# A change to a kernel

A Trainium2 kernel in raw Bass. Each change is traced through the code before it is run; then its result is given, and at the end why.

## The inputs

From the reference program:

~~~python
D_MODEL = 1024
BATCH = 1
SEQ = 512
DEPTH = 1
DEC_BATCH = 8
DEC_SEQ = 1
PAST_LEN = 2048
PAGE_SIZE = 128
ATT_HEADS = 8
ATT_HEAD_DIM = 64
ATT_WIDTH = ATT_HEADS * ATT_HEAD_DIM
MOBA_BLOCK = 256
MOBA_TOPK = 3
ATT_QUERY_CHUNK = 64
M_HEADS = 4
M_WIDTH = D_MODEL
M_V_DIM = M_WIDTH // M_HEADS
M_QK_DIM = M_V_DIM // 2
M_QK_WIDTH = M_HEADS * M_QK_DIM
M_CONV = 4
M_CHUNK = 64
NORM_EPS = 1e-6
NEG_SCORE = -1e30
COLUMN_WIDTHS = (ATT_WIDTH, ATT_WIDTH, ATT_WIDTH, ATT_WIDTH, 2 * M_QK_WIDTH, M_WIDTH, M_WIDTH, M_WIDTH,
                 2 * M_HEADS, D_MODEL, D_MODEL)
kernel_name = "moba_mlstm_gated_parallel_decoder_step"
F32 = jnp.float32
_drawn_inputs = setup_inputs
def setup_inputs(seed: int = 0) -> dict:
    key = jax.random.key(seed)
    ks = jax.random.split(key, 24)
    n_pages = PAST_LEN // PAGE_SIZE
    n_phys = (DEC_BATCH * n_pages * 5) // 4
    d_in = sum(COLUMN_WIDTHS)
    def nrm(k, shape, s=1.0):
        return s * jax.random.normal(k, shape, F32)
    page_table = jax.random.permutation(ks[0], n_phys)[:DEC_BATCH * n_pages]
    page_table = page_table.reshape(DEC_BATCH, n_pages).astype(jnp.int32)
    b_if = jnp.concatenate([nrm(ks[1], (DEPTH, M_HEADS), 0.1),
                            jnp.linspace(3.0, 6.0, M_HEADS, dtype=F32)[None] + nrm(ks[2], (DEPTH, M_HEADS), 0.1)],
                           axis=-1)
    return {
        "x_prompt": nrm(ks[3], (BATCH, SEQ, D_MODEL)),
        "x_sample": nrm(ks[4], (DEC_BATCH, DEC_SEQ, D_MODEL)),
        "cache_k": nrm(ks[5], (DEPTH, n_phys, PAGE_SIZE, ATT_HEADS, ATT_HEAD_DIM)),
        "cache_v": nrm(ks[6], (DEPTH, n_phys, PAGE_SIZE, ATT_HEADS, ATT_HEAD_DIM)),
        "state_C": nrm(ks[7], (DEPTH, DEC_BATCH, M_HEADS, M_V_DIM, M_QK_DIM)),
        "state_n": nrm(ks[8], (DEPTH, DEC_BATCH, M_HEADS, M_QK_DIM)),
        "state_m": nrm(ks[9], (DEPTH, DEC_BATCH, M_HEADS), 0.5),
        "state_conv": nrm(ks[10], (DEPTH, DEC_BATCH, M_CONV - 1, 2 * M_QK_WIDTH)),
        "page_table": page_table,
        "c_prompt": nrm(ks[11], (BATCH, D_MODEL)),
        "c_sample": nrm(ks[12], (DEC_BATCH, D_MODEL)),
        "w_ada": nrm(ks[13], (DEPTH, D_MODEL, 3 * D_MODEL), 0.5 * D_MODEL ** -0.5),
        "b_ada": nrm(ks[14], (DEPTH, 3 * D_MODEL), 0.02),
        "norm_g": 1.0 + nrm(ks[15], (DEPTH, D_MODEL), 0.05),
        "w_in": nrm(ks[16], (DEPTH, D_MODEL, d_in), D_MODEL ** -0.5),
        "b_if": b_if,
        "w_conv": nrm(ks[17], (DEPTH, M_CONV, 2 * M_QK_WIDTH), M_CONV ** -0.5),
        "b_conv": nrm(ks[18], (DEPTH, 2 * M_QK_WIDTH), 0.02),
        "m_norm_g": 1.0 + nrm(ks[19], (DEPTH, M_WIDTH), 0.05),
        "w_att": nrm(ks[20], (DEPTH, ATT_WIDTH, D_MODEL), ATT_WIDTH ** -0.5),
        "w_mlstm": nrm(ks[21], (DEPTH, M_WIDTH, D_MODEL), M_WIDTH ** -0.5),
        "w_out": nrm(ks[22], (DEPTH, D_MODEL, D_MODEL), D_MODEL ** -0.5),
        "final_g": 1.0 + nrm(ks[23], (D_MODEL,), 0.05),
    }
def setup_inputs(seed=0):
    import zlib
    import numpy as np
    out = dict(_drawn_inputs(seed))
    spreads = {}
    factors = {'cache_k': 8.0, 'cache_v': 8.0, 'm_norm_g': 8.0}
    for name, (base, spread) in spreads.items():
        noise = np.random.default_rng([zlib.crc32(name.encode()), seed]).standard_normal(out[name].shape)
        drawn = base * np.exp(spread * noise) if base else spread * noise
        out[name] = __import__('jax').numpy.asarray(drawn.astype(out[name].dtype))
    for name, factor in factors.items():
        out[name] = (out[name] * factor).astype(out[name].dtype)
    return out
~~~

## The kernel

This version passes the check below. Parts that the changes do not touch are left out, as marked.

~~~python
from contextlib import ExitStack
import concourse.bass as bass
from concourse import mybir
ALU = mybir.AluOpType
ACT = mybir.ActivationFunctionType
F32 = mybir.dt.float32
F32R = mybir.dt.float32r
I32 = mybir.dt.int32
AX = mybir.AxisListType.X
P = 128
D = 1024
KT = D // P
T = 512
TT = T // P
B = 8
NT = T + B
HALF = NT // 2
AH, DH = 8, 64
AW = AH * DH
PAIRS = AW // P
MH, MQ, MV = 4, 128, 256
# ... lines 22 to 27 left out
KSCALE = MQ ** -0.5
CQ, CK, CV, CZ = 0, 512, 1024, 1536
CMQK, CMV, CMO, CMZ = 2048, 3072, 4096, 5120
# ... lines 31 to 38 stand in the diff
V_G, V_MG, V_BC, V_WC, V_BA = 0, 8, 16, 24, 56
V_ROWS = V_BA + 24
class Chain:
    def __init__(self, eng, sem):
        self.eng, self.sem, self.base, self.k = eng, sem, 0, 0
    def __call__(self, ins):
        ins.then_inc(self.sem, 1)
# ... lines 46 to 50 left out
    def end(self, trips):
        assert self.k == self.per, (self.k, self.per)
        self.base, self.k = self.start + trips * self.per, 0
def decoder_step(nc, I, O):
# ... lines 55 to 58 left out
    w_att = I["w_att"][0].rearrange("(k p) n -> p k n", p=P)
    w_ml = I["w_mlstm"][0].rearrange("(k p) n -> p k n", p=P)
    w_out = I["w_out"][0].rearrange("(k p) n -> p k n", p=P)
    pages_k = I["cache_k"][0].rearrange("n t h d -> t n (h d)")
    pages_v = I["cache_v"][0].rearrange("n t h d -> t n (h d)")
    state_c = I["state_C"][0].rearrange("b h (u v) d -> v b (h u) d", v=P)
    new_c = O["C_s"][0].rearrange("b h (u v) d -> v b (h u) d", v=P)
    n_phys = I["cache_k"].shape[1]
    with ExitStack() as ctx:
# ... lines 68 to 70 left out
        def sem(name):
            assert name not in names
            names.add(name)
            return ctx.enter_context(nc.semaphore(name))
        ps = ctx.enter_context(nc.psum_tensor("ps", [P, 8, 512], F32))
        def zps(slot):
            return ps[:, 2 * slot:2 * slot + 2, 0:HALF]
        def halves(ap):
            return ap.rearrange("p (a n) -> p a n", a=2)
        ident = sb("ident", [P, P])
        ones = sb("ones", [P, P])
        cmask = sb("cmask", [P, P])
        upper = sb("upper", [P, P])
        rowsel = sb("rowsel", [B, B + 2, P])
# ... lines 85 to 92 left out
        hH = sb("hH", [P, KT, NT], F32R)
        hL = sb("hL", [P, KT, NT], F32R)
        hS = sb("hS", [P, KT, B])
        wraw = sb("wraw", [P, 4, KT, P])
        wH = sb("wH", [P, 2, KT, P], F32R)
        wL = sb("wL", [P, 2, KT, P], F32R)
        with nc.sbuf_tensor("sb_gated", [P, 6240], F32) as gated:
            pass
        ymT = gated[:, 0:4160].rearrange("p (k n) -> p k n", k=KT)
        yaT = gated[:, 4160:6240].rearrange("p (k n) -> p k n", k=PAIRS)
        uH = sb("uH", [P, KT, NT], F32R)
# ... lines 104 to 114 left out
        yaH = sb("yaH", [P, PAIRS, NT], F32R)
        yaL = sb("yaL", [P, PAIRS, NT], F32R)
        uL = sb("uL", [P, KT, NT], F32R)
        sb("arenaA_rest", [P, 10240 - 8320])
        arenaB = sb("arenaB", [P, 11900])
        used = [0]
        def work(n, shape=None, **kw):
            ap = arenaB[:, used[0]:used[0] + n]
            used[0] += n
            assert used[0] <= 11900, used
            return ap.rearrange(shape, **kw) if shape else ap
# ... lines 126 to 131 left out
        used[0] = 0
        qT = work(NT)
        kT = work(NT)
        vT = work(NT)
# ... lines 136 to 140 left out
        used[0] = 0
# ... lines 142 to 154 left out
        selm = work(P)[0:MH, :]
        used[0] = 0
        sga = work(KT * NT, "p (k n) -> p k n", k=KT)
        sgm = work(KT * NT, "p (k n) -> p k n", k=KT)
# ... lines 159 to 167 stand in the diff
        xN = work(TT * D, "p (j n) -> p j n", j=TT)
        yO = work(D)
        xs2 = work(D)[0:B, :]
        fg = work(D)
# ... lines 172 to 186 left out
        scr = sb("scr", [P, 1536])
# ... lines 188 to 202 left out
        cmpB = scr[0:B, 512:1024].rearrange("p (h n m) -> p h n m", h=AH, n=NBLK)
        pen = sb("pen", [B, AH * NBLK])
        pend = scr[0:B, 1024:1536].rearrange("p (b n) -> p b n", b=B)
        mxA = sb("mxA", [P, B * AH])
# ... lines 207 to 213 stand in the diff
        vS = sb("vS", [P, KT, B])
        wsc = sb("wsc", [P, TT])
        dl = sb("dl", [P, 4, TT])
        ssm = sb("ssm", [P, TT])
        kqN = sb("kqN", [B, 2 * AW])
# ... lines 219 to 222 left out
        abc = sb("abc", [P, B, 2 * MH])
        rbc = sb("rbc", [P, B, MH])
        dgS = sb("dgS", [B, B, 2 * MH])
        Cq = sb("Cq", [P, KT, B])
        sqS = sb("sqS", [P, KT, B])
        rmsS = sb("rmsS", [P, MH, B])
        ld_c, ld_vec, ld_small, ld_x, ld_xs = (sem(n) for n in ("ld_c", "ld_vec", "ld_small", "ld_x", "ld_xs"))
        ld_st, ld_n, ld_fin, ld_xo = (sem(n) for n in ("ld_st", "ld_n", "ld_fin", "ld_xo"))
# ... lines 231 to 233 left out
        ld_C = [sem(f"ld_C{i}") for i in range(2)]
        hi_done = sem("hi_done")
        lo_done = sem("lo_done")
        z_done = sem("z_done")
        z_free = sem("z_free")
# ... lines 239 to 252 left out
        sel_pe, sel_dve, sel_act = sem("sel_pe"), sem("sel_dve"), sem("sel_act")
        vsum_rdy, ys_mm, ys_ev, selm_rdy, mb_mm, w_exp, w_rdy, mlast_rdy, wsc_rdy = (
            sem(n) for n in ("vsum_rdy", "ys_mm", "ys_ev", "selm_rdy", "mb_mm", "w_exp", "w_rdy", "mlast_rdy", "wsc_rdy"))
        cv_rdy, sg_rdy, qk_rdy, st_mm, vt_mm, vt_ev, mpt_rdy, kt_mm, kw_rdy = (
            sem(n) for n in ("cv_rdy", "sg_rdy", "qk_rdy", "st_mm", "vt_mm", "vt_ev", "mpt_rdy", "kt_mm", "kw_rdy"))
        pv_mm, hn_ev, rs1_rdy, rs2_rdy, hn_rdy, cc_mm, c_ev, ht_mm, ym_done, v_one = (
            sem(n) for n in ("pv_mm", "hn_ev", "rs1_rdy", "rs2_rdy", "hn_rdy", "cc_mm", "c_ev", "ht_mm", "ym_done", "v_one"))
# ... lines 260 to 267 stand in the diff
            sem(n) for n in ("st_k", "st_v", "st_misc", "st_pre", "st_c", "st_C", "st_y"))
        dve_chain, act_chain, pool_chain = sem("dve_chain"), sem("act_chain"), sem("pool_chain")
# ... lines 270 to 272 left out
        def _(sp):
            def tile(j, n, src):
                sp.wait_ge(lo_done, n + 1)
                sp.dma_start(wraw[:, j % 4, 0:src.shape[1], :], src).then_inc(ld_w[j % 4], 16)
# ... lines 277 to 304 left out
            sp.wait_ge(ld_small, 64)
            def att_tile(j, t):
                return w_in[:, :, bass.ds(t * P + (CQ, CK, CV, CZ)[j], P)]
            def ml_tile(j, h):
                col, by = ((CMQK, MQ), (CMQK + MH * MQ, MQ), (CMV, MV), (CMV + P, MV), (CMO, MV), (CMO + P, MV),
                           (CMZ, MV), (CMZ + P, MV))[j]
# ... lines 311 to 320 stand in the diff
            def attention(t, following, tt_):
                n = T_ATT + 4 * t + 4
                tile(0, n, following(0, tt_))
# ... lines 324 to 343 left out
                    step(pages_v, s, 8 + s // 4 + 1, 4 * s)
# ... lines 345 to 372 stand in the diff
            sp.wait_ge(y_rdy, TT + 1)
            sp.dma_start(O["y_p"].rearrange("o (j p) d -> p (o j) d", p=P), xN).then_inc(st_y, 16)
            sp.dma_start(O["y_s"].rearrange("b o d -> (b o) d"), xs2).then_inc(st_y, 16)
            sp.wait_ge(st_y, 32)
        @block.tensor
        def _(pe):
            mm = nc.tensor.matmul
            tr = nc.tensor.transpose
            def ztile(j, n, xH, xL, ks=KT, part_ready=None):
                pe.wait_ge(lo_done, n + 5)
                pe.wait_ge(z_free, n + 1)
                s = j % 2
                for k in range(ks):
                    if part_ready:
                        pe.wait_ge(part_ready, 2 + k + 1)
                    for w, xs_ in ((wH, (xH, xL)), (wL, (xH,))):
                        for x in xs_:
                            for a in range(2):
                                last = mm(ps[:, 2 * s + a, 0:HALF], w[:, s, k, :], x[:, k, a * HALF:(a + 1) * HALF],
                                          start=(k == 0 and w is wH and x is xH), stop=(k == ks - 1 and w is wL))
                last.then_inc(z_done, 1)
# ... lines 394 to 486 left out
            def attention(t, before):
# ... lines 488 to 496 left out
                    pv(1).then_inc(pv_done, 1)
# ... lines 498 to 508 stand in the diff
                for j in range(TT):
                    last = tr(ps[:, 7, j * P:(j + 1) * P], vT[:, j * P:(j + 1) * P], ident[:, :])
# ... lines 511 to 622 left out
            mm(ps[:, 4, 128:192], ones[0:B * AH, :], dg64[:, :], start=True, stop=True).then_inc(sel_pe, 1)
            ztile(5, T_ML + 5, hH, hL)
            pe.wait_ge(sel_dve, 7)
            mm(ps[:, 4, 256:320], ones[:, :], mxA[:, :], start=True, stop=True).then_inc(sel_pe, 1)
            pe.wait_ge(sel_act, 2)
            pe.wait_ge(sel_dve, 8)
# ... lines 629 to 634 stand in the diff
            pe.wait_ge(sam_dve, 1)
            mm(ps[:, 7, 0:64], ones[0:B, :], dgS[:, :, :].rearrange("p b n -> p (b n)"), start=True, stop=True)\
                .then_inc(sam_pe, 1)
# ... lines 638 to 673 stand in the diff
                for i in range(TT):
                    tr(ps[:, 4 + 2 * s, i * P:(i + 1) * P], oT[:, s, i * P:(i + 1) * P], ident[:, :])
                tr(ps[0:B, 5 + 2 * s, 0:P], oT[:, s, T:NT], ident[:, :]).then_inc(ot_mm, 1)
# ... lines 677 to 684 left out
        @block.scalar
# ... lines 686 to 695 stand in the diff
                    ins = f(halves(dst), zps(j % 2), func)
                ins.then_inc(z_free, 1)
            act.sem_inc(z_free, 2)
            act.sem_inc(pt_ev, 1)
            act.sem_inc(hn_ev, 1)
            act.sem_inc(c_ev, 1)
# ... lines 702 to 747 left out
            def weights(e, t):
                act.wait_ge(smx, 2 * t + e + 1)
                for q, b, c in ((3, 4, 0), (2, 5, 0), (0, 5, 384), (1, 6, 0)):
                    last = f(prA[:, e, q, 0:(q + 1) * P], ps[:, b, c:c + (q + 1) * P], ACT.Exp,
                             bias=nmx[:, e, q:q + 1], scale=SCALE, accum_out=rsum[:, e, q:q + 1])
                last.then_inc(sexp, 1)
# ... lines 754 to 764 left out
            def attention(t, before):
                n, quad = T_ATT + 4 * t, t
                high(2, n + 2, quad)
                leave(0, n, (qT, ACT.Copy))
                if before:
                    turned(1, t - 1)
# ... lines 771 to 783 stand in the diff
                f(vN, ps[:, 7, :].rearrange("p (j n) -> p j n", j=TT), ACT.Copy).then_inc(vn_ev, 1)
# ... lines 785 to 821 left out
            def sums_leave(h):
                act.wait_ge(ys_mm, h)
                f(yaS[:, :, bass.ds(2 * h - 2, 2)].rearrange("p c e -> p e c"),
                  ps[:, 6, 0:2 * PAIRS].rearrange("p (e c) -> p e c", e=2), ACT.Copy).then_inc(ys_ev, 1)
# ... lines 826 to 832 left out
            def mlstm(h, first):
                n, quad = T_ML + 8 * h, T_ML // 4 + 2 * h
# ... lines 835 to 872 left out
                f(cout[0:1, 2 * P:3 * P], ps[0:1, 7, 2 * P:3 * P], ACT.Copy).then_inc(c_ev, 1)
                act.wait_ge(c_ev, h + 2)
                act.dma_start(O["C_p"][0, 0].rearrange("h (u v) d -> v (h u) d", v=P)[:, bass.ds(2 * h, 2), :],
                              cout[:, 0:2 * P].rearrange("p (u d) -> p u d", u=2)).then_inc(st_c, 16)
                act.dma_start(O["n_p"][0, 0][bass.ds(h, 1), :], cout[0:1, 2 * P:3 * P]).then_inc(st_c, 16)
# ... lines 878 to 887 stand in the diff
            f(preN.rearrange("p (a n) -> p a n", a=2), ps[0:11, 4:6, :], ACT.Copy).then_inc(sam_act, 1)
# ... lines 889 to 926 stand in the diff
                if j < 6:
                    high(j + 2, n + 2, (n + 2) // 4)
                if j >= 2:
                    act.wait_ge(ot_mm, j - 1)
                else:
                    act.wait_ge(u_lo, 2 + KT)
# ... lines 933 to 945 left out
            act.wait_ge(st_C, 16 + 16 * B)
        @block.gpsimd
        def _(pool):
            chain = Chain(pool, pool_chain)
            tt = nc.gpsimd.tensor_tensor
            def fill(ap, value, pattern, mult, op, other, base=0):
# ... lines 952 to 960 stand in the diff
            pool.sem_inc(u_lo, 2)
            chain(fill(ident[:, :], 0.0, [[-1, P]], 1, ALU.not_equal, 1.0))
            nc.gpsimd.memset(ones[:, :], 1.0)
# ... lines 964 to 973 left out
            tt(wifL[:, :, :], wif[:, :, :], wifH[:, :, :].bitcast(F32), ALU.subtract).then_inc(if_lo, 1)
            for j in range(TT):
                pool.wait_ge(h_hi, j + 1)
                tok = slice(j * P, (j + 1) * P)
                tt(hL[:, :, tok], htmp[:, j % 2], hH[:, :, tok].bitcast(F32), ALU.subtract).then_inc(h_lo, 1)
# ... lines 979 to 985 stand in the diff
                four = page[:, s % 4, :].rearrange("p (g n) -> p g n", g=STEP_PAGES)
                tt(four, four, qbc[:, s // 4:s // 4 + 1, :].broadcast_to([P, STEP_PAGES, AW]), ALU.mult)\
                    .then_inc(pool_mult, 1)
            def attention(t, before):
# ... lines 990 to 1003 stand in the diff
            def causal_weights(h):
# ... lines 1005 to 1007 left out
            def value_step(s, h):
                pool.wait_ge(ld_page[s % 4], 64 * (8 + 2 * h + s // 4 + 1))
                heads = page[:, s % 4, :].rearrange("p (g n) -> p g n", n=DH)
# ... lines 1011 to 1034 stand in the diff
                n = T_ML + 8 * h
# ... lines 1036 to 1072 stand in the diff
            v = nc.vector
            tt = v.tensor_tensor
            def over(ap, n):
                return ap.unsqueeze(len(ap.shape)).broadcast_to(list(ap.shape) + [n])
            dve.sem_inc(ya_done, 1)
            dve.sem_inc(ym_done, 1)
# ... lines 1079 to 1155 left out
            def key_step(s, t):
                if s in (3, 5, 7):
                    dve.wait_ge(pool_mult, 3 * t + (s - 3) // 2 + 1)
                else:
                    dve.wait_ge(ld_page[s % 4], 64 * (2 * t + s // 4 + 1))
                    dve.wait_ge(qbc_rdy, 2 * t + s // 4 + 1)
                    four = page[:, s % 4, :].rearrange("p (g n) -> p g n", g=STEP_PAGES)
                    chain(tt(four, four, qbc[:, s // 4:s // 4 + 1, :].broadcast_to([P, STEP_PAGES, AW]), ALU.mult))
                v.tensor_reduce(score[:, bass.ds((8 * t + s) * 32, 32)],
                                page[:, s % 4, :].rearrange("p (g n) -> p g n", n=DH), AX, ALU.add)\
                    .then_inc(page_free[s % 4], 1)
            def next_selector(e, t):
                dve.wait_ge(qbc_mm, 2 * t + e + 1)
                v.tensor_copy(selc[0:B, e, :], rowsel[:, bass.ds(2 * t + e + 2, 1), :].rearrange("p o n -> p (o n)"))\
# ... lines 1170 to 1176 stand in the diff
                ya = yaT[:, bass.ds(t, 1), 0:T].rearrange("p o n -> p (o n)")
                tt(ya, ya, ps[:, 7, :], ALU.mult).then_inc(ya_done, 1)
            def attention(t, before):
                n = T_ATT + 4 * t
                if before:
                    finish(t - 1)
# ... lines 1183 to 1192 stand in the diff
                    v.tensor_copy(qkvS[:, i, bass.ds(t, 1), :].rearrange("p o n -> p (o n)"), src[:, T:NT])
                causal_max(1, t)
                next_selector(1, t)
                key_step(1, t)
            for e in range(2):
                v.tensor_copy(selc[0:B, e, :], rowsel[:, e, :]).then_inc(selc_rdy, 1)
# ... lines 1199 to 1204 left out
            def convolve(e, h):
# ... lines 1206 to 1215 left out
                last.then_inc(cv_rdy, 1)
                v.tensor_copy(preS[:, bass.ds(h + MH * e, 1), :].rearrange("p o n -> p (o n)"), pre[:, e, T:T + 11])
# ... lines 1218 to 1224 stand in the diff
            dve.wait_ge(sel_dve, 1)
            dve.sem_inc(sel_dve, 1)
            dve.wait_ge(st_k, 16 * (1 + PAIRS))
            dve.wait_ge(st_v, 16 * (1 + PAIRS))
# ... lines 1229 to 1390 left out
            chain(tt(tS[:, :, :], tS[:, :, :], yaS[:, :, :], ALU.add))
# ... lines 1392 to 1443 stand in the diff
            dve.wait_ge(ld_xo, 48)
# ... lines 1445 to 1484 left out
~~~

## The check

Each version is built for the chip and then run in the instruction-level simulator with its race detector on. The run must end, and the outputs must be finite and agree with the reference within bounds. A version can fail by a data race, a semaphore race, a deadlock, NaN or inf, wrong values, a read of memory that it has not written, or a refusal by the build. The simulator fills memory that was never written with NaN and refuses most reads of bytes that still belong to an earlier tile.

## Change 1, to the kernel above

~~~diff
--- before.py
+++ after.py
@@ -31,8 +31,9 @@
 CIF, CGA, CGM = 6144, 6152, 7176
 T_ATT, T_ML = 0, 16
 T_GATE = T_ML + 32
-T_COMB = T_GATE + 16
-T_OUT = T_COMB + 16
+T_WA = T_GATE + 16
+T_WM = T_WA + 8
+T_OUT = T_WM + 8
 T_ALL = T_OUT + 8
 STEP_PAGES = 4
 KV_SLOTS = 4
@@ -159,9 +160,6 @@
         cS = work(2 * D, "p (s n) -> p s n", s=2)
         cW = work(D)
         selg = work(2 * P, "p (s n) -> p s n", s=2)
-        used[0] = 2 * KT * NT
-        utmp = work(2 * NT, "p (s n) -> p s n", s=2)
-        uu = work(2 * NT, "p (s n) -> p s n", s=2)
         used[0] = 0
         oT = work(2 * NT, "p (s n) -> p s n", s=2)
         oS = work(2 * B, "p (s n) -> p s n", s=2)
@@ -207,7 +205,7 @@
         mx64 = sb("mx64", [B * AH, 1])
         dg64 = sb("dg64", [B * AH, B * AH])
         preS = sb("preS", [P, KT, 11])
-        preN = cS[0:11, 0, :]
+        preN = scr[0:11, 512:1536]
         stT = sb("stT", [P, KT, 3 * B])
         cvS = sb("cvS", [P, KT, B])
         cvT = sb("cvT", [P, KT, B])
@@ -260,8 +258,8 @@
         sam_pe, sam_dve, sam_act = sem("sam_pe"), sem("sam_dve"), sem("sam_act")
         selg_rdy, kq_mm, cw_rdy, c_used, kq_used, cnew_rdy = (
             sem(n) for n in ("selg_rdy", "kq_mm", "cw_rdy", "c_used", "kq_used", "cnew_rdy"))
-        fin_pe, fin_dve, fin_act, ya_hi, ym_hi, ya_lo, ym_lo = (
-            sem(n) for n in ("fin_pe", "fin_dve", "fin_act", "ya_hi", "ym_hi", "ya_lo", "ym_lo"))
+        fin_pe, fin_dve, fin_act, ya_rdy, ya_hi, ym_hi, ya_lo, ym_lo = (
+            sem(n) for n in ("fin_pe", "fin_dve", "fin_act", "ya_rdy", "ya_hi", "ym_hi", "ya_lo", "ym_lo"))
         uu_rdy, u_hi, u_lo, ot_act, ot_rdy, ot_mm, y_acc, y_sq, y_var, y_std, y_rdy = (
             sem(n) for n in ("uu_rdy", "u_hi", "u_lo", "ot_act", "ot_rdy", "ot_mm", "y_acc", "y_sq", "y_var", "y_std", "y_rdy"))
         st_k, st_v, st_misc, st_pre, st_c, st_C, st_y = (
@@ -311,10 +309,8 @@
                 return w_in[:, :, bass.ds(h * by + col, P)]
             def gate_tile(j, t):
                 return w_in[:, :, bass.ds(t * 2 * P + (j // 2) * P + (CGA, CGM)[j % 2], P)]
-            def comb_tile(j, t):
-                return (w_att, w_ml)[j % 2][:, :, bass.ds(t * 2 * P + (j // 2) * P, P)]
-            def out_tile(j, t):
-                return w_out[:, :, bass.ds(t * 4 * P + j * P, P)]
+            def four(w):
+                return lambda j, t: w[:, :, bass.ds(t * 4 * P + j * P, P)]
             for j in range(4):
                 tile(j, T_ATT + j, att_tile(j, 0))
             sp.wait_ge(ada_used, 7)
@@ -345,28 +341,31 @@
             with sp.Fori(0, MH - 2) as h:
                 mlstm(h + 1, ml_tile, h + 2)
             mlstm(MH - 1, gate_tile, 0)
-            def gates(t, following, tt_):
+            def states(e, t):
+                sp.wait_ge(c_used, 2 * t + e + 1)
+                sp.dma_start(cS[:, e].rearrange("p (u d) -> p u d", u=KT),
+                             state_c[:, bass.ds(2 * t + e, 1)].rearrange("v o u d -> v (o u) d")).then_inc(ld_C[e], 16)
+            for j in range(4):
+                tile(j, T_GATE + 4 + j, gate_tile(j, 1))
+                if j == 1:
+                    sp.wait_ge(ym_done, 1 + MH)
+                    sp.wait_ge(st_c, 16 * (2 * MH + 2))
+                    states(0, 0)
+            states(1, 0)
+            with sp.Fori(0, 2) as t:
                 for j in range(4):
-                    tile(j, T_GATE + 4 * t + 4 + j, following(j, tt_))
-                    if j % 2 == 0:
-                        e = j // 2
-                        sp.wait_ge(c_used, 2 * t + e + 1)
-                        sp.dma_start(cS[:, e].rearrange("p (u d) -> p u d", u=KT),
-                                     state_c[:, bass.ds(2 * t + e, 1)].rearrange("v o u d -> v (o u) d")
-                                     ).then_inc(ld_C[e], 16)
-            sp.wait_ge(ym_done, 1 + MH)
-            sp.wait_ge(st_pre, 32)
-            sp.wait_ge(st_c, 16 * (2 * MH + 2))
-            with sp.Fori(0, 3) as t:
-                gates(t, gate_tile, t + 1)
-            gates(3, comb_tile, 0)
-            with sp.Fori(0, 3) as t:
+                    tile(j, T_GATE + 4 * t + 8 + j, gate_tile(j, t + 2))
+                    if j % 2 == 1:
+                        states(j // 2, t + 1)
+            for j in range(4):
+                tile(j, T_WA + j, four(w_att)(j, 0))
+            for e in range(2):
+                states(e, 3)
+            for n, w in ((T_WA + 4, w_att), (T_WM, w_ml), (T_WM + 4, w_ml), (T_OUT, w_out), (T_OUT + 4, w_out)):
                 for j in range(4):
-                    tile(j, T_COMB + 4 * t + 4 + j, comb_tile(j, t + 1))
-            for j in range(8):
-                tile(j, T_OUT + j, out_tile(j % 4, j // 4))
-                if j == 3:
-                    sp.wait_ge(uu_rdy, KT)
+                    tile(j, n + j, four(w)(j, 1 if n in (T_WA + 4, T_WM + 4, T_OUT + 4) else 0))
+                if n == T_OUT:
+                    sp.wait_ge(u_lo, 2 + KT)
                     sp.dma_start(xN, x_p.rearrange("(j p) d -> p j d", p=P)).then_inc(ld_xo, 16)
                     sp.dma_start(xs2, x_s).then_inc(ld_xo, 16)
                     sp.dma_start(fg, I["final_g"].rearrange("(o n) -> o n", o=1).broadcast_to([P, D])).then_inc(ld_xo, 16)
@@ -498,11 +497,11 @@
                 pe.wait_ge(z_free, n + 4)
                 pe.wait_ge(qbc_rdy, 2 * t + 1)
                 qk(0)
+                ztile(2, n + 2, hH, hL)
                 pe.wait_ge(ya_done, t + 1)
                 for j in range(TT):
                     last = tr(ps[:, 7, j * P:(j + 1) * P], kT[:, j * P:(j + 1) * P], ident[:, :])
                 last.then_inc(kn_mm, 1)
-                ztile(2, n + 2, hH, hL)
                 ztile(3, n + 3, hH, hL)
                 pe.wait_ge(kn_ev, t + 1)
                 pe.wait_ge(z_free, n + 5)
@@ -629,6 +628,8 @@
             mlstm(0, True)
             with pe.Fori(0, MH - 1) as h:
                 mlstm(h + 1, False)
+            ztile(0, T_GATE, hH, hL)
+            ztile(1, T_GATE + 1, hH, hL)
             page_sums(MH)
             pe.wait_ge(c_ev, 1 + MH)
             pe.wait_ge(ym_done, 1 + MH)
@@ -638,36 +639,44 @@
             for k in range(KT):
                 last = tr(ps[0:11, 4 + k // 4, (k % 4) * P:(k % 4 + 1) * P], preS[:, k, :], ident[:, :])
             last.then_inc(sam_pe, 1)
+            ztile(2, T_GATE + 2, hH, hL)
             pe.wait_ge(sam_dve, 3)
             pe.wait_ge(sam_act, 2)
             for k in range(KT):
                 last = tr(ps[0:B, 4 + k // 4, (k % 4) * P:(k % 4 + 1) * P], cvS[:, (k + 4) % KT, :], ident[:, :])
             last.then_inc(sam_pe, 1)
+            ztile(3, T_GATE + 3, hH, hL)
             pe.wait_ge(sam_dve, 4)
             mm(ps[:, 7, 64:96], ones[0:B, :], dgS[:, :, 0:MH], start=True, stop=True).then_inc(sam_pe, 1)
             pe.wait_ge(sam_dve, 5)
             pe.wait_ge(sam_act, 3)
-            with pe.Fori(0, 4) as t:
-                n = T_GATE + 4 * t
+            pe.wait_ge(ys_ev, MH)
+            def key_query(e, t):
+                pe.wait_ge(selg_rdy, 2 * t + e + 1)
+                pe.wait_ge(kq_used, 2 * t + e + 1)
+                for a in range(2):
+                    last = mm(ps[:, 4 + 2 * e + a, :], selg[0:B, e, :], kqN[:, a * AW:(a + 1) * AW],
+                              start=True, stop=True)
+                last.then_inc(kq_mm, 1)
+            with pe.Fori(0, 3) as t:
+                n = T_GATE + 4 * t + 4
                 for e in range(2):
-                    pe.wait_ge(selg_rdy, 2 * t + e + 1)
-                    pe.wait_ge(kq_used, 2 * t + e + 1)
-                    for a in range(2):
-                        last = mm(ps[:, 4 + 2 * e + a, :], selg[0:B, e, :], kqN[:, a * AW:(a + 1) * AW],
-                                  start=True, stop=True)
-                    last.then_inc(kq_mm, 1)
+                    key_query(e, t)
                     ztile(0, n + 2 * e, hH, hL)
                     ztile(1, n + 2 * e + 1, hH, hL)
-            pe.wait_ge(fin_dve, 1)
-            mm(ps[:, 4, 0:64], ones[:, :], sqS[:, :, :].rearrange("p k b -> p (k b)"), start=True, stop=True)\
-                .then_inc(fin_pe, 1)
             pe.wait_ge(ya_lo, 1)
-            pe.wait_ge(ym_lo, 1)
-            with pe.Fori(0, 4) as t:
-                n = T_COMB + 4 * t
-                for c in range(2):
-                    ztile(0, n + 2 * c, yaH, yaL, PAIRS)
-                    ztile(1, n + 2 * c + 1, hH, hL)
+            for j in range(8):
+                if j in (0, 2):
+                    key_query(j // 2, 3)
+                ztile(j, T_WA + j, yaH, yaL, PAIRS)
+                if j == 6:
+                    pe.wait_ge(fin_dve, 1)
+                    mm(ps[:, 4, 0:64], ones[:, :], sqS[:, :, :].rearrange("p k b -> p (k b)"), start=True, stop=True)\
+                        .then_inc(fin_pe, 1)
+            pe.wait_ge(ym_lo, 3)
+            with pe.Fori(0, 2) as t:
+                for j in range(4):
+                    ztile(j, T_WM + 4 * t + j, hH, hL)
             def out_turn(s, j):
                 pe.wait_ge(ot_rdy, j + 1)
                 pe.wait_ge(y_acc, j + 1)
@@ -686,10 +695,10 @@
         def _(act):
             chain = Chain(act, act_chain)
             f = nc.scalar.activation
-            def high(j, n, quad):
+            def high(j, n, quad, ks=KT):
                 act.wait_ge(ld_w[j % 4], 16 * (quad + 1))
                 act.wait_ge(z_done, n + 1)
-                f(wH[:, j % 2], wraw[:, j % 4], ACT.Copy).then_inc(hi_done, 1)
+                f(wH[:, j % 2, 0:ks], wraw[:, j % 4, 0:ks], ACT.Copy).then_inc(hi_done, 1)
             def leave(j, n, *dests):
                 act.wait_ge(z_done, n + 3)
                 for dst, func in dests:
@@ -771,13 +780,13 @@
                 leave(1, n + 1, (kT, ACT.Copy))
                 copy_out(0, t, before)
                 high(3, n + 3, quad)
+                weights(0, t)
+                leave(0, n + 2, (vT, ACT.Copy))
                 act.wait_ge(kn_mm, t + 1)
                 act.wait_ge(st_k, 16 * t + 16)
                 f(kN, ps[:, 7, :].rearrange("p (j n) -> p j n", j=TT), ACT.Copy).then_inc(kn_ev, 1)
                 act.wait_ge(kn_ev, t + 1)
                 act.dma_start(rows_out(O["k_p"], t), kN).then_inc(st_k, 16)
-                weights(0, t)
-                leave(0, n + 2, (vT, ACT.Copy))
                 high(0, n + 4, quad + 1)
                 act.wait_ge(vn_mm, t + 1)
                 act.wait_ge(st_v, 16 * t + 16)
@@ -878,10 +887,17 @@
             mlstm(0, True)
             with act.Fori(0, MH - 1) as h:
                 mlstm(h + 1, False)
-            sums_leave(MH)
             act.dma_start(O["conv_s"][0, :, 0:2, :], I["state_conv"][0, :, 1:3, :]).then_inc(st_misc, 16)
+            def gate_leave(j, t):
+                leave(j, T_GATE + 4 * t + j, ((sga, sgm)[j % 2][:, bass.ds(2 * t + j // 2, 1), :]
+                                              .rearrange("p o n -> p (o n)"), ACT.Sigmoid))
             act.wait_ge(ym_done, 1 + MH)
             act.wait_ge(st_c, 32 * MH + 32)
+            high(2, T_GATE + 2, T_GATE // 4)
+            gate_leave(0, 0)
+            high(3, T_GATE + 3, T_GATE // 4)
+            gate_leave(1, 0)
+            sums_leave(MH)
             act.wait_ge(sam_dve, 2)
             f(cvS[:, :, :], cvS[:, :, :], ACT.Silu).then_inc(sam_act, 1)
             act.wait_ge(sam_pe, 2)
@@ -889,38 +905,48 @@
             act.wait_ge(sam_act, 2)
             act.dma_start(O["conv_p"][0, 0], preN[0:3, :]).then_inc(st_pre, 16)
             act.dma_start(O["conv_s"][0, :, 2, :], preN[3:11, :]).then_inc(st_pre, 16)
+            high(0, T_GATE + 4, T_GATE // 4 + 1)
+            gate_leave(2, 0)
             act.wait_ge(sam_pe, 3)
             act.wait_ge(st_misc, 16 * 5)
             f(kqN[:, :].rearrange("p (a n) -> p a n", a=2), ps[0:B, 4:6, :], ACT.Copy).then_inc(sam_act, 1)
+            high(1, T_GATE + 5, T_GATE // 4 + 1)
+            gate_leave(3, 0)
             act.wait_ge(sam_dve, 4)
             act.dma_start(O["n_s"][0], nN).then_inc(st_misc, 16)
-            with act.Fori(0, 4) as t:
-                n, quad = T_GATE + 4 * t, T_GATE // 4 + t
+            act.wait_ge(ya_rdy, 1)
+            f(yaH[:, :, :], yaT, ACT.Copy).then_inc(ya_hi, 1)
+            def states_out(e, t):
+                act.wait_ge(cnew_rdy, 2 * t + e + 1)
+                act.dma_start(new_c[:, bass.ds(2 * t + e, 1)].rearrange("v o u d -> v (o u) d"),
+                              cW.rearrange("p (u d) -> p u d", u=KT)).then_inc(st_C, 16)
+            with act.Fori(0, 3) as i:
+                n, quad = T_GATE + 4 * i + 4, T_GATE // 4 + i + 1
                 for j in range(4):
                     high((j + 2) % 4, n + j + 2, quad + (j + 2) // 4)
-                    leave(j, n + j, ((sga, sgm)[j % 2][:, bass.ds(2 * t + j // 2, 1), :].rearrange("p o n -> p (o n)"),
-                                     ACT.Sigmoid))
+                    gate_leave(j, i + 1)
                     if j % 2 == 1:
-                        act.wait_ge(cnew_rdy, 2 * t + j // 2 + 1)
-                        act.dma_start(new_c[:, bass.ds(2 * t + j // 2, 1)].rearrange("v o u d -> v (o u) d"),
-                                      cW.rearrange("p (u d) -> p u d", u=KT)).then_inc(st_C, 16)
-            act.wait_ge(fin_dve, 2)
-            f(rmsS[:, :, :], rmsS[:, :, :], ACT.Sqrt).then_inc(fin_act, 1)
-            act.wait_ge(fin_dve, 3)
-            f(yaH[:, :, :], yaT, ACT.Copy).then_inc(ya_hi, 1)
-            act.wait_ge(z_done, 2 + T_COMB)
-            f(hH[:, :, :], ymT, ACT.Copy).then_inc(ym_hi, 1)
-            act.wait_ge(ym_lo, 1)
-            act.wait_ge(ya_lo, 1)
-            with act.Fori(0, 4) as t:
-                n, quad = T_COMB + 4 * t, T_COMB // 4 + t
+                        states_out(j // 2, i)
+            for j in range(8):
+                if j == 2:
+                    act.wait_ge(z_done, 2 + T_WA)
+                    f(hH[:, :, 0:T], ymT[:, :, 0:T], ACT.Copy).then_inc(ym_hi, 1)
+                if j in (2, 4):
+                    states_out(j // 2 - 1, 3)
+                if j == 6:
+                    act.wait_ge(fin_dve, 2)
+                    f(rmsS[:, :, :], rmsS[:, :, :], ACT.Sqrt).then_inc(fin_act, 1)
+                    act.wait_ge(fin_dve, 3)
+                    f(hH[:, :, T:NT], ymT[:, :, T:NT], ACT.Copy).then_inc(ym_hi, 1)
+                high(j + 2, T_WA + j + 2, (T_WA + j + 2) // 4, PAIRS if j < 6 else KT)
+            with act.Fori(0, 2) as t:
+                n, quad = T_WM + 4 * t, T_WM // 4 + t
                 for j in range(4):
                     high((j + 2) % 4, n + j + 2, quad + (j + 2) // 4)
-                    if j % 2 == 1:
-                        c = j // 2
-                        act.wait_ge(uu_rdy, 2 * t + c + 1)
-                        f(uH[:, bass.ds(2 * t + c, 1), :].rearrange("p o n -> p (o n)"), uu[:, c, :], ACT.Copy)\
-                            .then_inc(u_hi, 1)
+                    act.wait_ge(uu_rdy, 4 * t + j + 1)
+                    act.wait_ge(ym_lo, 3)
+                    c = bass.ds(4 * t + j, 1)
+                    f(uH[:, c, :], sgm[:, c, :], ACT.Copy).then_inc(u_hi, 1)
             act.wait_ge(uu_rdy, KT)
             for j in range(8):
                 n = T_OUT + j
@@ -952,9 +978,10 @@
                 chain(nc.gpsimd.memset(ap, value))
                 return nc.gpsimd.affine_select(out=ap, in_=ap, compare_op=op, fill=other, base=base, pattern=pattern,
                                                channel_multiplier=mult)
-            def low(j, n, quad):
+            def low(j, n, ks=KT):
                 pool.wait_ge(hi_done, n + 1)
-                tt(wL[:, j % 2], wraw[:, j % 4], wH[:, j % 2].bitcast(F32), ALU.subtract).then_inc(lo_done, 1)
+                tt(wL[:, j % 2, 0:ks], wraw[:, j % 4, 0:ks], wH[:, j % 2, 0:ks].bitcast(F32), ALU.subtract)\
+                    .then_inc(lo_done, 1)
             pool.sem_inc(lo_done, 4)
             for slot in range(KV_SLOTS):
                 pool.sem_inc(page_free[slot], 1)
@@ -979,7 +1006,7 @@
             pool.wait_ge(h_hi, TT + 1)
             tt(hL[:, :, T:NT], hS[:, :, :], hH[:, :, T:NT].bitcast(F32), ALU.subtract).then_inc(h_lo, 1)
             for n in range(2):
-                low(n, n, 0)
+                low(n, n)
             def key_step(s, t):
                 pool.wait_ge(ld_page[s % 4], 64 * (2 * t + s // 4 + 1))
                 pool.wait_ge(qbc_rdy, 2 * t + s // 4 + 1)
@@ -990,14 +1017,14 @@
                 n = T_ATT + 4 * t
                 if before:
                     key_step(3, t - 1)
-                low(2, n + 2, 0)
+                low(2, n + 2)
                 if before:
                     key_step(5, t - 1)
-                low(3, n + 3, 0)
+                low(3, n + 3)
                 if before:
                     key_step(7, t - 1)
-                low(0, n + 4, 0)
-                low(1, n + 5, 0)
+                low(0, n + 4)
+                low(1, n + 5)
             attention(0, False)
             with pool.Fori(0, PAIRS - 1) as t:
                 attention(t + 1, True)
@@ -1011,24 +1038,24 @@
                 tt(heads, heads, score[:, bass.ds((8 * h + s) * 32, 32)].unsqueeze(2).broadcast_to([P, 32, DH]),
                    ALU.mult).then_inc(pool_mult, 1)
             key_step(3, PAIRS - 1)
-            low(2, T_ML + 2, 0)
+            low(2, T_ML + 2)
             key_step(5, PAIRS - 1)
-            low(3, T_ML + 3, 0)
+            low(3, T_ML + 3)
             key_step(7, PAIRS - 1)
             pool.wait_ge(ya_done, 1 + PAIRS)
             nc.gpsimd.memset(v1[:, :, MV:MV + 1], 1.0).then_inc(v_one, 1)
             nc.gpsimd.memset(pre[:, :, 0:3], 0.0).then_inc(v_one, 1)
             for j in range(3):
-                low(j, T_ML + 4 + j, 0)
+                low(j, T_ML + 4 + j)
             pool.wait_ge(w_exp, 1)
-            low(3, T_ML + 7, 0)
+            low(3, T_ML + 7)
             causal_weights(0)
             pool.wait_ge(sel_dve, 8)
             value_step(1, 0)
             value_step(3, 0)
-            low(0, T_ML + 8, 0)
+            low(0, T_ML + 8)
             value_step(5, 0)
-            low(1, T_ML + 9, 0)
+            low(1, T_ML + 9)
             value_step(7, 0)
             with pool.Fori(0, MH - 1) as i:
                 h = i + 1
@@ -1036,37 +1063,46 @@
                 for j in range(8):
                     if j == 2:
                         pool.wait_ge(w_exp, h + 1)
-                    low((j + 2) % 4, n + j + 2, 0)
+                    low((j + 2) % 4, n + j + 2)
                     if j == 2:
                         causal_weights(h)
                     if j % 2 == 1:
                         value_step(j, h)
-            pool.wait_ge(sam_dve, 5)
-            with pool.Fori(0, 4) as t:
-                n = T_GATE + 4 * t
-                for e in range(2):
-                    low(2, n + 2 * e + 2, 0) if e == 0 else low(0, n + 4, 0)
-                    low(3, n + 2 * e + 3, 0) if e == 0 else low(1, n + 5, 0)
-                    pool.wait_ge(ld_C[e], 16 * t + 16)
-                    pool.wait_ge(st_C, 32 * t + 16 * e + 16)
-                    pool.wait_ge(c_used, 2 * t + e + 2)
-                    tt(cW.rearrange("p (h n) -> p h n", h=MH), cS[:, e].rearrange("p (h n) -> p h n", h=MH),
-                       abc[:, bass.ds(2 * t + e, 1), 0:MH].rearrange("p o h -> p (o h)").unsqueeze(2)
-                       .broadcast_to([P, MH, 2 * MQ]), ALU.mult).then_inc(cw_rdy, 1)
+            for j in range(4):
+                low((j + 2) % 4, T_GATE + j + 2)
             pool.wait_ge(ya_hi, 1)
             tt(yaL[:, :, :], yaT, yaH[:, :, :].bitcast(F32), ALU.subtract).then_inc(ya_lo, 1)
-            with pool.Fori(0, 4) as t:
-                n = T_COMB + 4 * t
+            pool.wait_ge(sam_dve, 5)
+            def decayed_state(e, t):
+                pool.wait_ge(ld_C[e], 16 * t + 16)
+                pool.wait_ge(st_C, 32 * t + 16 * e + 16)
+                pool.wait_ge(c_used, 2 * t + e + 2)
+                tt(cW.rearrange("p (h n) -> p h n", h=MH), cS[:, e].rearrange("p (h n) -> p h n", h=MH),
+                   abc[:, bass.ds(2 * t + e, 1), 0:MH].rearrange("p o h -> p (o h)").unsqueeze(2)
+                   .broadcast_to([P, MH, 2 * MQ]), ALU.mult).then_inc(cw_rdy, 1)
+            with pool.Fori(0, 3) as t:
+                n = T_GATE + 4 * t + 4
+                for e in range(2):
+                    decayed_state(e, t)
+                    low(2 + 2 * e, n + 2 * e + 2)
+                    low(3 + 2 * e, n + 2 * e + 3)
+            decayed_state(0, 3)
+            for j in range(8):
+                if j == 2:
+                    decayed_state(1, 3)
+                if j == 4:
+                    pool.wait_ge(ym_hi, 1)
+                    tt(hL[:, 0:4, 0:T], ymT[:, 0:4, 0:T], hH[:, 0:4, 0:T].bitcast(F32), ALU.subtract).then_inc(ym_lo, 1)
+                low(j + 2, T_WA + j + 2, PAIRS if j < 6 else KT)
+            with pool.Fori(0, 2) as t:
+                n = T_WM + 4 * t
                 for j in range(4):
-                    low((j + 2) % 4, n + j + 2, 0)
-                    if j % 2 == 1:
-                        c = j // 2
-                        pool.wait_ge(u_hi, 2 * t + c + 1)
-                        tt(uL[:, bass.ds(2 * t + c, 1), :].rearrange("p o n -> p (o n)"), uu[:, c, :],
-                           uH[:, bass.ds(2 * t + c, 1), :].rearrange("p o n -> p (o n)").bitcast(F32),
-                           ALU.subtract).then_inc(u_lo, 1)
+                    low((j + 2) % 4, n + j + 2)
+                    pool.wait_ge(u_hi, 4 * t + j + 1)
+                    c = bass.ds(4 * t + j, 1)
+                    tt(uL[:, c, :], sgm[:, c, :], uH[:, c, :].bitcast(F32), ALU.subtract).then_inc(u_lo, 1)
             for j in range(6):
-                low(j + 2, T_OUT + j + 2, 0)
+                low(j + 2, T_OUT + j + 2)
         @block.vector
         def _(dve):
             chain = Chain(dve, dve_chain)
@@ -1170,7 +1206,7 @@
                     .then_inc(selc_rdy, 1)
             def finish(t):
                 normalise(1, t)
-                for s in (2, 3, 4, 5):
+                for s in (2, 3, 4):
                     key_step(s, t)
                 dve.wait_ge(z_free, T_ATT + 4 * t + 6)
                 dve.wait_ge(pv_done, t + 1)
@@ -1183,10 +1219,11 @@
                 next_selector(0, t)
                 causal_max(0, t)
                 if before:
-                    key_step(6, t - 1)
+                    key_step(5, t - 1)
+                    key_step(7, t - 1)
                 normalise(0, t)
                 if before:
-                    key_step(7, t - 1)
+                    key_step(6, t - 1)
                 key_step(0, t)
                 for i, src, at in ((0, qT, 3), (1, kT, 4), (2, vT, 5)):
                     dve.wait_ge(z_free, n + at)
@@ -1218,7 +1255,7 @@
             dve.wait_ge(ya_done, 1 + PAIRS)
             v.tensor_copy(selm, rowsel[0:MH, 0, :]).then_inc(selm_rdy, 1)
             tt(tS[:, :, :], qkvS[:, 0], qkvS[:, 1], ALU.mult).then_inc(sel_dve, 1)
-            for s in (6, 7):
+            for s in (5, 6, 7):
                 key_step(s, PAIRS - 1)
             for slot in range(KV_SLOTS):
                 dve.wait_ge(page_free[slot], 1 + 2 * PAIRS)
@@ -1392,52 +1429,67 @@
             chain(tt(yaT[:, :, T:NT], yaT[:, :, T:NT], tS[:, :, :], ALU.mult))
             for e in range(2):
                 v.tensor_copy(selg[0:B, e, :], rowsel[:, e, :]).then_inc(selg_rdy, 1)
-            with dve.Fori(0, 4) as t:
+            dve.sem_inc(ya_rdy, 1)
+            def new_state(e, t):
+                dve.wait_ge(kq_mm, 2 * t + e + 1)
+                v.tensor_copy(selg[0:B, e, :], rowsel[:, bass.ds(2 * t + e + 2, 1), :]
+                              .rearrange("p o n -> p (o n)")).then_inc(selg_rdy, 1)
+                dve.wait_ge(cw_rdy, 2 * t + e + 1)
+                four = cS[:, e].rearrange("p (h u n) -> p h u n", h=MH, u=2)
+                key = ps[:, 4 + 2 * e, :].rearrange("p (h n) -> p h n", h=MH).unsqueeze(2)
+                query = ps[:, 5 + 2 * e, :].rearrange("p (h n) -> p h n", h=MH).unsqueeze(2)
+                val = vS[:, :, bass.ds(2 * t + e, 1)].rearrange("p (h u) o -> p h (u o)", u=2)
+                chain(tt(four, key.broadcast_to([P, MH, 2, MQ]), over(val, MQ), ALU.mult))
+                tt(cW, cW, cS[:, e], ALU.add).then_inc(cnew_rdy, 1)
+                dve.wait_ge(cnew_rdy, 2 * t + e + 1)
+                tt(four, cW.rearrange("p (h u n) -> p h u n", h=MH, u=2), query.broadcast_to([P, MH, 2, MQ]),
+                   ALU.mult).then_inc(kq_used, 1)
+                dve.wait_ge(kq_used, 2 * t + e + 3)
+                v.tensor_reduce(Cq[:, :, bass.ds(2 * t + e, 1)].rearrange("p k o -> p (k o)"),
+                                cS[:, e].rearrange("p (k n) -> p k n", k=KT), AX, ALU.add).then_inc(c_used, 1)
+            def halved(ap, c):
+                return ap[:, bass.ds(c, 1), :].rearrange("p o (a n) -> p (o a) n", a=2)
+            def attention_leaves(c):
+                dve.wait_ge(z_done, T_WA + c + 3)
+                tt(halved(sga, c), zps(c % 2), halved(sga, c), ALU.mult).then_inc(z_free, 1)
+            with dve.Fori(0, 3) as t:
                 chain.loop(t, 2 * 1)
-                for e in range(2):
-                    dve.wait_ge(kq_mm, 2 * t + e + 1)
-                    v.tensor_copy(selg[0:B, e, :], rowsel[:, bass.ds(2 * t + e + 2, 1), :]
-                                  .rearrange("p o n -> p (o n)")).then_inc(selg_rdy, 1)
-                    dve.wait_ge(cw_rdy, 2 * t + e + 1)
-                    four = cS[:, e].rearrange("p (h u n) -> p h u n", h=MH, u=2)
-                    key = ps[:, 4 + 2 * e, :].rearrange("p (h n) -> p h n", h=MH).unsqueeze(2)
-                    query = ps[:, 5 + 2 * e, :].rearrange("p (h n) -> p h n", h=MH).unsqueeze(2)
-                    val = vS[:, :, bass.ds(2 * t + e, 1)].rearrange("p (h u) o -> p h (u o)", u=2)
-                    chain(tt(four, key.broadcast_to([P, MH, 2, MQ]), over(val, MQ), ALU.mult))
-                    tt(cW, cW, cS[:, e], ALU.add).then_inc(cnew_rdy, 1)
-                    dve.wait_ge(cnew_rdy, 2 * t + e + 1)
-                    tt(four, cW.rearrange("p (h u n) -> p h u n", h=MH, u=2), query.broadcast_to([P, MH, 2, MQ]),
-                       ALU.mult).then_inc(kq_used, 1)
-                    dve.wait_ge(kq_used, 2 * t + e + 3)
-                    v.tensor_reduce(Cq[:, :, bass.ds(2 * t + e, 1)].rearrange("p k o -> p (k o)"),
-                                    cS[:, e].rearrange("p (k n) -> p k n", k=KT), AX, ALU.add).then_inc(c_used, 1)
-            chain.end(4)
+                new_state(0, t)
+                new_state(1, t)
+            chain.end(3)
+            dve.wait_ge(z_free, 2 + T_WA)
+            new_state(0, 3)
+            attention_leaves(0)
+            attention_leaves(1)
+            new_state(1, 3)
+            for c in range(2, 5):
+                attention_leaves(c)
             dve.wait_ge(c_used, 2 + B)
             C4 = Cq[:, :, :].rearrange("p (h u) b -> p h u b", u=2)
             chain(tt(C4, C4, rbc[:, :, :].rearrange("p b h -> p h b").unsqueeze(2).broadcast_to([P, MH, 2, B]), ALU.mult))
             tt(sqS[:, :, :], Cq[:, :, :], Cq[:, :, :], ALU.mult).then_inc(fin_dve, 1)
+            attention_leaves(5)
+            dve.wait_ge(ym_hi, 1)
+            tt(hL[:, 4:KT, 0:T], ymT[:, 4:KT, 0:T], hH[:, 4:KT, 0:T].bitcast(F32), ALU.subtract).then_inc(ym_lo, 1)
             dve.wait_ge(fin_pe, 1)
             chain(v.tensor_reduce(rmsS[:, :, :], ps[:, 4, 0:64].rearrange("p (h u b) -> p h b u", u=2, b=B), AX, ALU.add))
             v.tensor_scalar(rmsS[:, :, :], rmsS[:, :, :], 1.0 / MV, EPS, ALU.mult, ALU.add).then_inc(fin_dve, 1)
+            attention_leaves(6)
             dve.wait_ge(fin_act, 1)
             chain(v.reciprocal(rmsS[:, :, :], rmsS[:, :, :]))
             chain(tt(C4, C4, rmsS[:, :, :].unsqueeze(2).broadcast_to([P, MH, 2, B]), ALU.mult))
             tt(ymT[:, :, T:NT], ymT[:, :, T:NT], Cq[:, :, :], ALU.mult).then_inc(fin_dve, 1)
-            dve.wait_ge(ym_hi, 1)
-            tt(hL[:, :, :], ymT, hH[:, :, :].bitcast(F32), ALU.subtract).then_inc(ym_lo, 1)
-            dve.wait_ge(st_C, 16 + 16 * B)
-            with dve.Fori(0, 4) as t:
-                n = T_COMB + 4 * t
-                for c in range(2):
-                    ga = sga[:, bass.ds(2 * t + c, 1), :].rearrange("p o (a n) -> p (o a) n", a=2)
-                    gm = sgm[:, bass.ds(2 * t + c, 1), :].rearrange("p o (a n) -> p (o a) n", a=2)
-                    dve.wait_ge(u_lo, 2 * t + c + 1)
-                    dve.wait_ge(z_done, n + 2 * c + 3)
-                    tt(halves(utmp[:, c, :]), zps(0), ga, ALU.mult).then_inc(z_free, 1)
-                    dve.wait_ge(z_done, n + 2 * c + 4)
-                    tt(halves(uu[:, c, :]), zps(1), gm, ALU.mult).then_inc(z_free, 1)
-                    dve.wait_ge(z_free, n + 2 * c + 4)
-                    tt(uu[:, c, :], uu[:, c, :], utmp[:, c, :], ALU.add).then_inc(uu_rdy, 1)
+            attention_leaves(7)
+            dve.wait_ge(ym_hi, 2)
+            tt(hL[:, :, T:NT], ymT[:, :, T:NT], hH[:, :, T:NT].bitcast(F32), ALU.subtract).then_inc(ym_lo, 1)
+            with dve.Fori(0, 2) as t:
+                for j in range(4):
+                    c = 4 * t + j
+                    dve.wait_ge(z_done, c + (T_WM + 3))
+                    tt(halved(sgm, c), zps(j % 2), halved(sgm, c), ALU.mult).then_inc(z_free, 1)
+                    dve.wait_ge(z_free, c + (T_WM + 3))
+                    tt(sgm[:, bass.ds(c, 1), :], sgm[:, bass.ds(c, 1), :], sga[:, bass.ds(c, 1), :], ALU.add)\
+                        .then_inc(uu_rdy, 1)
             def gated_sample(j):
                 dve.wait_ge(ot_act, j + 1)
                 tt(oT[:, j % 2, T:NT], oS[:, j % 2, :], modT[:, 16 + j, 0:B], ALU.mult).then_inc(ot_rdy, 1)
~~~

### Trace

1. Hunks in order.
 - Tile numbers: `T_WA`=64, `T_WM`=72, `T_OUT`=80, total 88.
 - `utmp`/`uu` dropped from arenaB.
 - `preN` moves from `cS` to `scr[0:11, 512:1536]`.
 - New semaphore `ya_rdy`.
 - SP: weight tiles and `states` reordered; the `st_pre` wait goes; the `xN` load now waits on `u_lo`.
 - PE attention: `ztile(2)` ahead of the kT transposes. PE tail: gate tiles 48..51 spread through the sample steps, key_query split out, w_att tiles then w_ml tiles.
 - ACT: `high` gains `ks`; kN leaves later; gates, yaH and hH copies move; uH is taken from `sgm`.
 - Pool: `low` loses quad and gains `ks`; `decayed_state` is split out; half of hL and all of uL are written there.
 - DVE: key steps 5, 6, 7 reordered; `new_state`, `attention_leaves`, and in-place gating in sga/sgm.

2. Signatures. Every printed `low` call drops its old third argument; `low(2 + 2 * e, n + 2 * e + 2)` gives slots 2,3,4,5, taken mod 2 and mod 4. `low` runs 50..53, then 54..65 in three trips, 66..73, 74..81, 82..87: no gap. `high` runs 50..53, 54..65, 66..73, 74..81, then the OUT ones. The weight counts agree: tile 64 waits quad 16, tile 72 quad 18.

3. Half-loaded tiles. w_att tiles fill only k=0..3 of `wraw`. Tiles 64 and 65 go through the loop with `ks=KT`, so k=4..7 is the old gate weight: written memory, and `ztile(..., PAIRS)` never reads it. Tiles 66..71 use PAIRS; 72 and 73 use KT after a full load.

4. Attention on PE/ACT. Can `leave(0, n + 2, (vT...))` overwrite vT while DVE still copies the previous pair's sample columns? It used to follow `kn_mm`, hence `ya_done`. Now `weights(0, t)` precedes it and waits `smx` 2t+1, made by `causal_max(0, t)`, which DVE reaches after `finish(t-1)` and that copy. Closed. For a cycle: PE issues qk(0), tile n+2, transposes, tile n+3; ACT has `high(3)` before weights, and the kN copy before `high(0, n+4)`. PE's `kn_ev` wait is later than both. No cycle.

5. Key steps. Per pair DVE does 0,1 then 2,3,4 then 5,7,6. Slots 1,3,2 each keep their own order (1→5, 3→7, 2→6), and pool_mult targets 3t+1, 3t+2, 3t+3 still match Pool's 3,5,7. Three slots are still multiplied after the loop, `(5, 6, 7)`. DVE now waits for step 7 before `normalise(0,t)`; Pool's step 7 follows `low(3, n+3)`, whose `high(3)` precedes `weights` on ACT, so nothing loops. The guard in `copy_out` that protects `qbc` slot 1, and the SP page order, are left out.

6. Gate start. PE issues 48 and 49 before `page_sums(MH)`. ACT `high(2, 50)` needs z_done 51, that is tile 48; gate_leave(0,0) frees it. `ztile(2, 50)` needs z_free 51, met. ACT `high(0, 52)` needs tile 50, issued right after sam_pe 2, and stands after the preN copy. `high(1, 53)` needs tile 51, issued after sam_pe 3, and stands after the kqN copy. Each wait looks backward. sga/sgm overlay mLSTM buffers, but ACT waits `ym_done` 1+MH and `st_c` first; remaining arena readers are in left-out lines.

7. Bank 6. `sums_leave(MH)` reads it now after gate leaves, while key_query(1,0) writes banks 6 and 7. The added `pe.wait_ge(ys_ev, MH)` orders these. Banks 4 and 5 are held by sam_act 3, bank 7 by sam_dve 5. The PSUM page of the Trainium skill says two engines in one bank and quadrant at once raise an error, so these waits matter; gate tiles stay in banks 0..3.

8. State loop. First trip: SP loads states(0,0) after ym_done, then states(1,0). Pool decayed(0,0) needs st_C 16, an initial value; decayed(1,0) needs 32, from `states_out(0,0)`, after tile 53's leave. Low 52 and 53 were done before the loop, so tile 53 runs. Trip t=1: SP's states(0,2) waits c_used 5, new_state(0,1); tiles 58 and 59 are already in. Last: decayed(1,2) needs st_C 96, five outputs, the fifth after tile 61. Low 64 and 65 follow it.

9. Handover at tile 64. DVE waits `z_free, 2 + T_WA`, so ACT's increments are complete before DVE's, and every sigmoid is written. `new_state(0,3)` needs kq_mm 7; PE issues that before tile 64. Tile 66 needs z_free 67, the leave of tile 64, which follows new_state(0,3). decayed(1,3) needs st_C 128, from `states_out(0,3)` at ACT j=2. `states_out(1,3)` at j=4 needs new_state(1,3), after leaves 0 and 1. Tile 68 then needs the leave of tile 66. No cycle.

10. Final norm. DVE fin_dve 1 after leave 4 (tile 68); leave 5; fin_pe comes after tile 70, whose z_free 71 needs leave 4. ACT at j=6 waits fin_dve 2 and 3; DVE's leave 6 between them needs tile 70, whose high was ACT j=4. Leave 7 needs tile 71, high at j=5. Progresses. Bank 4 was last read by new_state(0,3), ahead of fin_dve 1.

11. hH and hL. ACT overwrites hH after z_done 66, all 64 earlier tiles finished. Pool and DVE write disjoint k halves of hL after ym_hi 1, DVE the tail after ym_hi 2; PE waits `ym_lo, 3`, the full total of the three increments, so their order cannot matter.

12. Is uH laid over ymT? `gated` is released just before uH is allocated, so probably yes. ACT's `act.wait_ge(ym_lo, 3)` puts the uH writes after all ymT readers. yaH over pages is held by `ya_rdy`, raised after the chained yaT tail write and the yaS sum.

13. uH from sgm. DVE's sum waits its own z_free c+75 (2 + 73 + c), so both product writes have landed. ACT waits uu_rdy c+1, Pool u_hi c+1. Then xN occupies 1056..5151 of arenaB over sga/sgm; SP waits u_lo 10, all eight Pool reads, and ACT's oT for j<2 waits the same. Closed.

14. preN in scr: 1024 columns, end 1536, fits. Its output DMAs lose SP's `st_pre` wait; a later writer of scr would have to be in lines left out. The printed scr aliases, `cmpB` and `pend`, are named for the selection stage; their users are left out.

15. Forecast: the printed order holds throughout. The riskiest new access is uH written over ymT, closed by `ym_lo, 3`; the residual doubt is the unseen scr and qbc users, which would show as a data race. A pass is expected.

Verdict before the run: it passes the check (chance of passing: 77 in 100).

### Result

The version passed the check.

## Why change 1 passed

A near version failed with a data race:

~~~text
RaceCondition: Single-core race (core 0)
WRITE(sb_arenaB) without proper synchronization with prior op READ(sb_arenaB) which is Pool instruction #158, but this WRITE is only synchronized with Pool instructions through #157. The current op is SDMA packets on HWDGE queue of SP (qSPDynamicHW) engines 0,1,2,3,4,5,6,7 (#371 on engine 0).
Prior Instruction I-7365 :  PL TensorTensor out=[dt.float32r@sb_uL_set:R[Pool_tmp_7378][[4160, 128], [1, 520]]] in=[dt.float32@sb_arenaB_set:R[Pool_tmp_7372][[11900, 128], [1, 520]], dt.float32@sb_uH_set:R[Pool_tmp_7376][[4160, 128], [1, 520]]] op=AluOpType.subtract  update:S[u_lo]++1
[cut]
~~~

From that version to this one:

~~~diff
--- before.py
+++ after.py
@@ -366,5 +366,5 @@
                     tile(j, n + j, four(w)(j, 1 if n in (T_WA + 4, T_WM + 4, T_OUT + 4) else 0))
                 if n == T_OUT:
-                    sp.wait_ge(uu_rdy, KT)
+                    sp.wait_ge(u_lo, 2 + KT)
                     sp.dma_start(xN, x_p.rearrange("(j p) d -> p j d", p=P)).then_inc(ld_xo, 16)
                     sp.dma_start(xs2, x_s).then_inc(ld_xo, 16)
~~~

The easiest place to break is the reload of arenaB. The combined product now stays in `sgm`, 4160..8319, where Pool reads it last: `tt(uL[:, c, :], sgm[:, c, :], ...)`. The loads `xN` (1056..5151), `xs2` (6176..7199) and `fg` (7200..8223) reuse those columns. `sp.wait_ge(u_lo, 2 + KT)` holds them: `u_lo` starts at 2 and each of the eight subtractions adds one.

The near version waited `uu_rdy, KT`, which shows that DVE's sums are done, but not Pool's last `uL` subtractions. That was enough while Pool read `uu`, at 9360..10399, beyond the loads. Its other shield, the wait of `tile` for tile 83, `lo_done` 84, proves lows 0..79. On Pool, low 79 is followed directly by the chunk-5 subtraction, on 6760..7279. This fits "only synchronized with Pool instructions through #157" with the read at #158, a `uL` subtraction. `xN` meets only chunks 0 and 1, already covered.

The message does not name the load. Engines 0 to 7 point to `xs2`, likely: its 8 rows give k = 8 by the DMA page of the Trainium skill.

The deciding rule comes from code and message: where only a wait orders a load after another engine's reads, that wait must cover the last reader of the overwritten bytes.

The trace in hindsight. The forecast was right. Step 13 decided it: it places the `xN` load over `sga` and `sgm` and closes with `u_lo` 10, all eight Pool reads. It names only `xN`; the near version's message fits `xs2` better, but its wait covers all three loads. Step 5's "Three slots are still multiplied after the loop" is false of DVE there: `key_step` multiplies only step 6, while 5 and 7 wait `pool_mult`; before the change that loop held (6, 7). Step 15 is wrong to call `uH` over `ymT` a new access: the old ACT code already wrote `uH`, in the same allocation, behind `act.wait_ge(ym_lo, 1)`; a new overlap is that of the loads with Pool's reads of `sgm`. Steps 4, 5, 6, 12 and 14 rested partly on left-out lines (`causal_max`, `copy_out`, the arena readers, the overlay of `yaH`, the users of `scr`). The pass settles the `scr` and `qbc` doubts for the simulator only; the chip is not run.

To carry over. When a change drops a staging buffer and works in place, recheck every later load into that arena: its wait must cover the last reader on any engine, as here Pool's `u_lo` does and the producer's `uu_rdy` does not.
